# A change to a kernel

A Trainium2 kernel in Tile. Each change is traced through the code before it is run; then its result is given, and at the end why.

## The inputs

From the reference program:

~~~python
D_MODEL = 1024
BATCH = 1
SEQ = 512
DEPTH = 1
D_MIX = D_MODEL
N_GROUPS = 4
GROUP_W = D_MIX // N_GROUPS
A_HEADS = 4
A_QK_DIM = GROUP_W // A_HEADS // 2
A_V_DIM = 2 * A_QK_DIM
B_HEADS = 4
B_HEAD_DIM = GROUP_W // B_HEADS
MOBA_BLOCK = 256
MOBA_TOPK = 3
C_HEADS = 4
C_V_DIM = GROUP_W // C_HEADS
C_K_DIM = C_V_DIM // 2
GLA_RANK = 16
GLA_TAU = 16.0
GLA_CHUNK = 64
D_WIDTH = GROUP_W
D_BLOCKS = 4
D_BLOCK_DIM = D_WIDTH // D_BLOCKS
CONV_W = 4
LRU_C = 8.0
N_EXPERTS = 32
TOP_K = 4
D_FF = D_MODEL
SWIGLU_ALPHA = 1.702
SWIGLU_LIMIT = 7.0
MOE_BLOCK = 128
Q_BLOCK = 128
EPS = 1e-6
A_Q = A_HEADS * 2 * A_QK_DIM
A_K = A_HEADS * 2 * A_QK_DIM
A_V = A_HEADS * A_V_DIM
B_Q = GROUP_W
B_K = GROUP_W
B_V = GROUP_W
C_Q = C_HEADS * C_K_DIM
C_K = C_HEADS * C_K_DIM
C_V = C_HEADS * C_V_DIM
C_G = GLA_RANK
C_R = C_HEADS * C_V_DIM
D_X = D_WIDTH
D_G = D_WIDTH
D_IN = A_Q + A_K + A_V + B_Q + B_K + B_V + C_Q + C_K + C_V + C_G + C_R + D_X + D_G
~~~

The reference program's inputs, by name, type and shape:

~~~text
x: float32 [1, 512, 1024]
c: float32 [1, 1024]
ada_w: float32 [1, 1024, 6144]
ada_b: float32 [1, 6144]
norm1_g: float32 [1, 1024]
norm2_g: float32 [1, 1024]
w_in: float32 [1, 1024, 2832]
w_out: float32 [1, 1024, 1024]
a_q_gain: float32 [1, 32]
a_k_gain: float32 [1, 32]
a_lam_q1: float32 [1, 32]
a_lam_k1: float32 [1, 32]
a_lam_q2: float32 [1, 32]
a_lam_k2: float32 [1, 32]
a_out_gain: float32 [1, 64]
b_q_gain: float32 [1, 64]
b_k_gain: float32 [1, 64]
c_w_g2: float32 [1, 16, 128]
c_b_g: float32 [1, 128]
c_out_gain: float32 [1, 64]
d_conv_w: float32 [1, 4, 256]
d_conv_b: float32 [1, 256]
d_w_a: float32 [1, 4, 64, 64]
d_b_a: float32 [1, 256]
d_w_x: float32 [1, 4, 64, 64]
d_b_x: float32 [1, 256]
d_lambda: float32 [1, 256]
router_w: float32 [1, 1024, 32]
router_b: float32 [1, 32]
exp_w_up: float32 [1, 32, 1024, 2048]
exp_b_up: float32 [1, 32, 2048]
exp_w_down: float32 [1, 32, 1024, 1024]
exp_b_down: float32 [1, 32, 1024]
~~~

## The kernel

This version passes the check below. Parts that the changes do not touch are left out, as marked.

~~~python
import contextlib
import numpy as np
import concourse.bacc as bacc
import concourse.bass as bass
import concourse.tile as tile
from concourse import mybir
from concourse.bass_utils import run_bass_kernel_spmd
F32 = mybir.dt.float32
F32R = mybir.dt.float32r
BF16 = mybir.dt.bfloat16
U32 = mybir.dt.uint32
I32 = mybir.dt.int32
AF = mybir.ActivationFunctionType
OP = mybir.AluOpType
AX = mybir.AxisListType
PSUM = bass.MemoryType.PSUM
S, D, E, FF = 512, 1024, 32, 1024
# ... lines 18 to 35 left out
def consts():
# ... lines 37 to 44 left out
    ii = i[None]
# ... lines 46 to 77 left out
def layout(inp):
    f = lambda n: np.asarray(inp[n])
    r = {}
    r["x"] = np.ascontiguousarray(f("x")[0].reshape(4, 128, D).transpose(1, 0, 2))
    ada = f("ada_w")[0].reshape(2, 4, 128, 6, 4, 2, 128)
    a1 = ada[:, :, :, 0:2].transpose(4, 0, 2, 1, 5, 3, 6).reshape(8, 128, 2048)
    a0 = ada[:, :, :, 0:2, 0].transpose(4, 2, 0, 1, 3, 5).reshape(2, 128, 2048)
    r["ada1"] = np.concatenate([a0, a1[2:]], 0)
    ada2 = f("ada_w")[0].reshape(8, 128, 6, 2, 512)[:, :, 2:6]
    r["ada2"] = np.ascontiguousarray(ada2.transpose(2, 3, 1, 0, 4).reshape(8, 128, 8, 512))
    r["adab2"] = np.ascontiguousarray(f("ada_b")[0][2048:].reshape(1, 4096))
    w_in = f("w_in")[0].reshape(8, 128, -1)
    for g, names in GROUPS:
        r["w" + g] = np.ascontiguousarray(w_in[:, :, group_cols(names)].transpose(1, 0, 2))
    r["wout"] = np.ascontiguousarray(f("w_out")[0].reshape(8, 128, D).transpose(1, 0, 2))
    r["rw"] = np.ascontiguousarray(f("router_w")[0].reshape(8, 128, E).transpose(1, 0, 2))
    r["wg2"] = np.ascontiguousarray(f("c_w_g2")[0])
    bd = np.zeros((128, 2, 2, 128), np.float32)
    for a, n in enumerate(("d_w_a", "d_w_x")):
# ... lines 97 to 101 left out
    pc = np.zeros((128, NPCOL), np.float32)
# ... lines 103 to 105 left out
    col = lambda v: np.asarray(v).reshape(-1, 128).T
# ... lines 107 to 110 left out
    for n, s in (("aqg", "a_q_gain"), ("akg", "a_k_gain"), ("bqg", "b_q_gain"), ("bkg", "b_k_gain"), ("aog", "a_out_gain"),
                 ("cog", "c_out_gain")):
        v = f(s)[0]
        put(n, np.tile(v, 128 // v.size)[:, None])
    put("cbg", col(f("c_b_g")[0]))
    cw = f("d_conv_w")[0]
    put("convw", cw.reshape(4, 2, 128).transpose(2, 1, 0).reshape(128, 8))
# ... lines 118 to 121 left out
    put("alam", np.broadcast_to(np.concatenate([f("a_lam_q1")[0], f("a_lam_q2")[0], f("a_lam_k1")[0], f("a_lam_k2")[0]]), (128, 128)))
# ... lines 123 to 125 left out
    put("rb", np.broadcast_to(f("router_b")[0], (128, 32)))
# ... lines 127 to 129 left out
class Arena:
    def __init__(self, pool, name, n, dt):
        self.tiles = [pool.tile([128, 4096], dt, name=f"{name}{i}") for i in range(n)]
        self.freed = [[0] * 8 for _ in range(n)]
# ... lines 134 to 138 left out
    def alloc(self, nslots, key=None, short=False):
        best = None
        for a, fr in enumerate(self.freed):
            if a >= self.own and not short:
                continue
            for s in range(0, 8 - nslots + 1):
# ... lines 145 to 148 left out
                while size < 8:
# ... lines 150 to 156 left out
        if best is None:
            raise MemoryError(f"arena full: {sum(f is None for fr in self.freed for f in fr)} slots used, want {nslots}; live {[(k, v[2]) for k, v in self.live.items()]}")
        _, a, s = best
# ... lines 160 to 162 left out
        self.live[key] = (a, s, nslots)
        self.peak = max(self.peak, sum(f is None for fr in self.freed for f in fr))
        return ap
    def free(self, key):
        a, s, n = self.live.pop(key)
        self.clock += 1
        for i in range(s, s + n):
            self.freed[a][i] = self.clock
def bc(ap, shape):
    return ap.broadcast_to(list(shape))
SHORT = {"acx", "diag", "xs", "junk", "xnT", "ada", "hk", "w1r", "xb", "bd", "cq", "ck", "xc", "rg", "ig", "th", "sgt", "la", "hh", "gT", "lz", "gg", "bb",
         "eb", "qi", "kU", "kUn", "Sst", "hr", "X", "F", "atd", "at", "atx", "cv", "lateC", "osq", "oC", "gr", "dg", "dgg", "aq", "ak"}
class Mem:
    def __init__(self, pool, nf, nr):
        self.F = Arena(pool, "af", nf, F32)
        self.R = Arena(pool, "ar", nr, F32R)
        self.where = {}
    def extend(self, pool, name, n, dt, stay=True):
        ar = self.R if dt == F32R else self.F
        ar.tiles += [pool.tile([128, 4096], dt, name=f"{name}{i}") for i in range(n)]
        ar.freed += [[0] * 8 for _ in range(n)]
# ... lines 184 to 187 left out
        assert all(f is not None for fr in ar.freed[-n:] for f in fr), "tiles in use"
        del ar.tiles[-n:], ar.freed[-n:]
        ar.own = min(ar.own, len(ar.tiles))
    def __call__(self, key, shape, dt=F32):
        n = int(np.prod(shape[1:]))
        ar = self.R if dt == F32R else self.F
        assert key not in self.where, key
        ap = ar.alloc((n + 511) // 512, key, key.rstrip("0123456789") in SHORT)[:, :n]
        self.where[key] = ar
        if len(shape) > 2:
            names = "abcd"[:len(shape) - 1]
            ap = ap.rearrange(f"p ({' '.join(names)}) -> p {' '.join(names)}", **dict(zip(names[:-1], shape[1:-1])))
        return ap
    def free(self, *keys):
# ... lines 202 to 224 stand in the diff
    def add(self, gen, start=0.0, speed=1.0):
        self.live.append([gen, start, speed, None])
    def done(self, name):
        self.flags[name] = self.cur[1]
    def run(self):
        while self.live:
            ready = [x for x in self.live if x[3] is None or x[3] in self.flags]
            assert ready, [x[3] for x in self.live]
            at = lambda x: max(x[1], self.flags.get(x[3], 0.0))
            x = self.cur = min(ready, key=at)
            x[1], x[3] = at(x), None
            try:
                r = next(x[0])
            except StopIteration:
# ... lines 239 to 245 left out
ET = mybir.EngineType
ORD = {ET.PE, ET.DVE, ET.Activation, ET.Pool}
MORD = ((0, 2, 1, 3), (2, 1, 0, 3), (3, 0, 2, 1), (0, 3, 2, 1), (2, 0, 1, 3), (0, 2, 3, 1))
PORD = (("BQ", "BK", "CRDG"), ("BQ", "CRDG", "BK"), ("CRDG", "BQ", "BK"))
SPEED = dict(gd=0.587, gc=2.041, projs=0.642, cd=0.596, a=0.724, b=0.157, mod0=7.028, mod2=0.281, out=0.162, route=1.95, first=1.4)
OPT = dict(pin=2, gx=10, old=1, po=1, hp=4, sp=5, am1=1, am2=0, pe=6, wt=4, m_g1=0, m_sc2=0, m_sh2=0, m_g2=1, mord=4, db=2, gw=0, rt=12.125, st=4.73)
def emit_pre(nc, tc, I, O, P, M, switch):
    dma = nc.sync.dma_start
    V, A, G, T = nc.vector, nc.scalar, nc.gpsimd, nc.tensor
    act = A.activation
    free = M.free
    M.F.oldest = bool(OPT["old"])
    TABLES = "natural_log_exp_and_others"
    gates = P.tile([128, 4, E], F32, name="gates")
    posm = P.tile([128, 4, E], F32, name="posm")
    counts = P.tile([128, E], F32, name="counts")
    cst = P.tile([128, NEARLY], F32, name="cst")
    ident, ones, iota = (cst[:, i * 128:(i + 1) * 128] for i in range(3))
    hm = cst[:, 384:388]
    res = dict(gates=gates, posm=posm, counts=counts, ident=ident, ones=ones, iota=iota)
    class Ring:
        def __init__(self, key, n, shape, dt=F32):
            self.b = [M(f"{key}{i}", shape, dt) for i in range(n)]
            self.keys = [f"{key}{i}" for i in range(n)]
# ... lines 270 to 273 left out
        def free(self):
            free(*self.keys)
    with tc.tile_pool(name="pre", bufs=1) as pool:
        def t(name, shape, dt=F32, bufs=None):
            return pool.tile(shape, dt, name=name, bufs=bufs)
        cnt = [0, 0]
        A.preload_act_table_set(TABLES)
        pcol = t("pcol", [128, NPCOL])
        dma(pcol, I["pcol"])
        pc = lambda n, i=None, k=1: pcol[:, PCOL[n][0]:PCOL[n][0] + PCOL[n][1]] if i is None else pcol[:, PCOL[n][0] + i:PCOL[n][0] + i + k]
        dma(cst, I["cst"][:, :NEARLY])
        xs = M("xs", [128, 4, D])
        adar = Ring("ada", 6, [128, 2048])
        for tt in range(4):
            dma(xs[:, tt], I["x"][:, tt])
        aws = [adar()]
        dma(aws[0], I["ada1"][0])
        cond = t("cond", [128, 8])
        ec = t("ec", [128, 8])
        act(ec, pc("c"), AF.Exp, scale=-1.0)
        V.tensor_scalar(ec, ec, 1.0, None, op0=OP.add)
# ... lines 295 to 297 left out
        G.memset(epsc, EPS)
        def rsq(out, in_, scale):
            act(out, in_, AF.Ln, scale=scale, bias=epsc)
            act(out, out, AF.Exp, scale=-0.5)
        def split(src, H, L, pool_eng=0):
            A.copy(H, src)
            (G if pool_eng else V).tensor_tensor(L, src, H.bitcast(F32), op=OP.subtract)
# ... lines 305 to 307 left out
        def qk_norm(bank, pt, blk, dim, gain, key):
            o, sq = M(key, [128, 512]), sqr()
# ... lines 310 to 316 left out
        with tc.tile_pool(name="pp", bufs=1, space=PSUM) as psp:
            ps = lambda tag="s": psp.tile([128, 512], F32, name="ps_" + tag, bufs={"acc": 4, "s": 3, "t": 1}[tag])
            ms = t("ms", [128, 4])
            rs = t("rs", [128, 4])
# ... lines 321 to 323 left out
            for tt in range(4):
                act(junk, xs[:, tt], AF.Square, accum_out=ms[:, tt:tt + 1])
                rsq(rs[:, tt:tt + 1], ms[:, tt:tt + 1], 1.0 / D)
                V.tensor_scalar(diag[:, tt], ident, rs[:, tt:tt + 1], None, op0=OP.mult)
            raws, scs = [], []
            def load_w(ks):
                for k in ks:
                    raws.append(wrr()[:, 0:768])
                    dma(raws[k], I["wG1"][:, k])
            acs = {}
            acr = Ring("acx", 5, [128, 512])
            def mod1(k2, q):
                if k2 > 3:
                    return
                if k2:
                    aws.append(adar())
                    dma(aws[-1], I["ada1"][2 * k2 + q])
                n, w = (4, 512) if k2 else (8, 256)
                if k2 == 0:
                    c = acr()
                    acs[k2] = acs.get(k2, []) + [(c[:, 0:256], c[:, 256:512])]
                elif q == 0:
                    acs[k2] = [(acr(),)]
                for i in range(n):
                    jc = i if k2 == 0 else 4 * q + i
                    a = aws[2 * k2 + q][:, i * w:(i + 1) * w]
                    ac = acs[k2][-1]
# ... lines 351 to 355 left out
            def mod1_end(k2, kks=(0, 1)):
                p = ps("t")
                for a in range(2 * kks[0], 2 * kks[-1] + 2):
                    pair = [x[:, a * 128:(a + 1) * 128] for x in acs[k2][0]] if k2 else [x[:, a % 2 * 128:(a % 2 + 1) * 128] for x in acs[k2][a // 2]]
                    for i, x in enumerate(pair):
                        T.matmul(p[:, a:a + 1], x, ones[:, 0:1], start=i == 0, stop=i == len(pair) - 1)
                for kk in kks:
                    k = 2 * k2 + kk
                    sc = t("sc", [128, 3], bufs=6)
# ... lines 365 to 377 left out
            def prepare(k):
                wH, wL = wHr()[:, 0:768], wLr()[:, 0:768]
                split(raws[k], wH, wL, 1)
                sc, hk = scs[k], hkr()
# ... lines 382 to 396 left out
            with tc.manual_schedule(engines=ORD):
# ... lines 398 to 410 left out
                banks = [ps("acc") for _ in range(4)] + [ps("s") for _ in range(2)]
                for k in range(8):
                    if k in (0, 2, 4):
                        load_w(((2,), (3, 4), (5, 6, 7))[k // 2])
                    wH, wL = prepare(k) if k else w01
# ... lines 416 to 470 left out
            def split_w(raw, n):
                wH, wL = wHr()[:, :n], wLr()[:, :n]
# ... lines 473 to 475 left out
            def proj_T(g, out):
                n = I["w" + g].shape[2]
                nt = n // 128
                banks = [ps("acc") for _ in range(nt)]
                kc, ko = 1024 // n, 512 // n
                for k0 in range(0, 8, kc):
                    rv = wrr().rearrange("p (k n) -> p k n", k=kc)
                    dma(rv, I["w" + g][:, k0:k0 + kc])
                    for k1 in range(0, kc, ko):
                        wH, wL = split_w(rv[:, k1:k1 + ko].rearrange("p k n -> p (k n)"), 512)
# ... lines 486 to 494 left out
            def proj_N(g, out):
                n = I["w" + g].shape[2]
                banks = [ps("acc") for _ in range(4)]
                kc = 1024 // n
                for k0 in range(0, 8, kc):
# ... lines 500 to 502 left out
                    for k1 in range(kn):
                        k = k0 + k1
                        wH, wL = split_w(rv[:, k1], n)
# ... lines 506 to 583 left out
            def gla():
# ... lines 585 to 620 left out
                def level(s):
                    X = M(f"X{s}", [128, 512])
# ... lines 623 to 682 left out
                for tt in range(4):
                    sl = slice(tt * 128, (tt + 1) * 128)
                    at = atr()
                    for X, mk, eng in ((X16, "m16", V), (X8, "m8", G)):
# ... lines 687 to 689 left out
                        pv = p.rearrange("p (h i) -> p h i", h=4)
# ... lines 691 to 794 left out
            def attn_b():
# ... lines 796 to 799 left out
                for j in range(4):
                    for tl in range(2):
# ... lines 802 to 807 left out
                        if j % 2:
                            s = slice(j * 128 - 128, j * 128 + 128)
                            H, L = y_tile(2 + tl) if j == 1 else (yH[2 + tl], yL[2 + tl])
# ... lines 811 to 816 left out
            cols = {n: P.tile([128, 8], F32, name="col_" + n) for n in ("sh2", "sc2")}
            rw2 = t("rw2", [128, 8, E])
            rbc = t("rbc", [128, E])
            def mod2():
                adar = Ring("adb", 2, [128, 2, 512])
                for v, nm in [((0, "g1"), (1, "sh2"), (2, "sc2"), (3, "g2"))[i] for i in MORD[OPT["mord"]]]:
                    if nm in cols:
                        dst = cols[nm]
                    else:
                        dst = rows[nm] = M("row_" + nm, [128, D])
                    for half in range(2):
# ... lines 828 to 831 left out
                        for q in range(4):
                            aw = adar()
                            dma(aw, I["ada2"][v * 2 + half, :, 2 * q:2 * q + 2])
                            for jc in range(2):
                                cs = cond[:, 2 * q + jc:2 * q + jc + 1]
# ... lines 837 to 906 left out
            sg = []
            def gate_d():
# ... lines 909 to 911 left out
                c0 = float(np.sqrt(2.0 / np.pi))
# ... lines 913 to 980 left out
            def wout(ks, pair, banks):
                for k in ks:
                    for hf, w in enumerate(wout_w(k)):
                        for i, tt in enumerate(pair):
                            wout_mm(k, tt, banks[2 * i + hf], w, first=k == 6)
                    yield 2.6
            def wout_last(ks, pair, banks):
                ws = [(k, hf, w) for k in ks for hf, w in enumerate(wout_w(k))]
                for i, tt in enumerate(pair):
                    for k, hf, w in ws:
                        wout_mm(k, tt, banks[2 * i + hf], w, last=k == ks[-1])
                    for hf in range(2):
                        hs = slice(hf * 512, (hf + 1) * 512)
                        V.tensor_tensor(acc[tt][:, hs], banks[2 * i + hf], acc[tt][:, hs], op=OP.add)
                    done(f"x{tt}")
                    yield OPT["st"]
            def out_proj():
                yield "g1"
                yield "yD"
                for tt in (0, 1):
                    acc[tt] = M(f"acc{tt}", [128, D])
                    dma(acc[tt], I["x"][:, tt])
                for rnd, pair in enumerate(((0, 1), (2, 3))):
                    banks = [ps("acc") for _ in range(4)]
                    yield from wout((6, 7), pair, banks)
                    yield "yC"
                    yield from wout((4, 5), pair, banks)
                    if rnd:
                        free(*[f"y{p}{i}" for p in "HL" for i in (4, 5, 6, 7)])
                        res["Pm"] = M("P", [128, 4, 256], F32R)
                    yield "yA"
                    yield from wout((0, 1), pair, banks)
                    yield f"yB{rnd}"
                    if rnd == 0:
                        switch()
                        h2["H"] = res["h2H"] = M("h2H", [128, 4, D], F32R)
                        h2["L"] = res["h2L"] = M("h2L", [128, 4, D], F32R)
                    yield from wout_last((2, 3), pair, banks)
                    if rnd == 0:
                        for tt in (2, 3):
                            acc[tt] = M(f"acc{tt}", [128, D])
                            dma(acc[tt], I["x"][:, tt])
                free("row_g1", *[f"y{p}{i}" for p in "HL" for i in (0, 1, 2, 3)])
                done("out")
            h2 = {}
            def route(tt):
                with tc.high_priority() if tt >= OPT["hp"] else contextlib.nullcontext():
                    a = acc[tt]
                    m2 = ms2[:, tt:tt + 1]
                    act(h2["H"][:, tt], a, AF.Square, accum_out=m2)
                    rsq(m2, m2, 1.0 / D)
                    hT = M("hT", [128, 8, 128])
                    for hf in range(2):
                        p = ps("s")
                        for k4 in range(4):
                            k = hf * 4 + k4
                            T.transpose(p[:, k4 * 128:(k4 + 1) * 128], a[:, k * 128:(k + 1) * 128], ident)
                        dst = hT[:, hf * 4:hf * 4 + 4].rearrange("p a b -> p (a b)")
                        if hf:
                            A.copy(dst, p)
                        else:
                            V.tensor_copy(dst, p)
                    pl = ps("t")
                    for k in range(8):
                        T.matmul(pl[:, 0:E], hT[:, k], rw2[:, k], start=k == 0, stop=k == 7)
                    V.scalar_tensor_tensor(lg[:, tt], pl[:, 0:E], m2, rbc, op0=OP.mult, op1=OP.add)
                    free("hT")
                    oh = t("oh", [128, E, 4], bufs=2)
# ... lines 1049 to 1051 left out
                    V.tensor_tensor(oh, bc(io.unsqueeze(2), (128, E, 4)), bc(ixf[:, tt, 0:4].unsqueeze(1), (128, E, 4)), op=OP.is_equal)
                    V.tensor_reduce(sel[:, tt], oh, axis=AX.X, op=OP.add)
                    V.tensor_copy(selb[:, tt], sel[:, tt])
                    place(tt)
                    act(h2["H"][:, tt], a, AF.Copy, scale=m2)
                    i = V.scalar_tensor_tensor(h2["L"][:, tt], a, m2, h2["H"][:, tt].bitcast(F32), op0=OP.mult, op1=OP.subtract)
                    if tt >= OPT["pin"]:
                        tc.keep_in_program_order(i)
                done(f"r{tt}")
                yield OPT["rt"]
                V.tensor_scalar(e4[:, tt], m8[:, tt, 0:4], m8[:, tt, 0:1], None, op0=OP.subtract)
# ... lines 1063 to 1065 left out
                V.tensor_tensor(oh, oh, bc(e4[:, tt].unsqueeze(1), (128, E, 4)), op=OP.mult)
                V.tensor_reduce(gates[:, tt], oh, axis=AX.X, op=OP.add)
                yield 2.0
            bdR = P.tile([96, D], F32R, name="bdR")
            def load_bdn():
                bdn = M("bdn", [128, D])[0:96]
                for r in (0, 32, 64):
                    dma(bdn[r:r + 32], I["bdn"])
                A.copy(bdR, bdn)
                V.tensor_tensor(bdR[64:96], bdn[64:96], bdR[64:96].bitcast(F32), op=OP.subtract)
                free("bdn")
            def down_bias(tt, bank):
                gT = P.tile([96, 128], F32R, name="gTd", bufs=1)
                p = bank()[0:96, 0:128]
                for r in (0, 32, 64):
                    T.matmul(p[r:r + 32], gates[:, tt], ident, start=True, stop=True)
                A.copy(gT, p)
                V.tensor_tensor(gT[32:64], p[32:64], gT[32:64].bitcast(F32), op=OP.subtract)
                for hf in range(2):
                    hs = slice(hf * 512, hf * 512 + 512)
# ... lines 1086 to 1089 left out
                    G.tensor_tensor(acc[tt][:, hs], acc[tt][:, hs], tmp, op=OP.add)
                    free("tmpd")
                dma(O[tt * 128:(tt + 1) * 128], acc[tt])
                if tt == 0:
                    dma(O[S:S + 128], acc[tt])
                free(f"acc{tt}")
            def place(tt):
                p = ps("t")[:, 0:E]
# ... lines 1098 to 1100 left out
                V.scalar_tensor_tensor(posm[:, tt], p, 1.0, sel[:, tt], op0=OP.add, op1=OP.mult)
                V.tensor_scalar(posm[:, tt], posm[:, tt], -1.0, None, op0=OP.add)
            def routes():
                for tt in range(4):
                    yield f"x{tt}"
                    yield "sc2"
                    yield "sh2"
                    yield from route(tt)
                    if tt == 1:
                        yield "g2"
                        if OPT["db"] == 0:
                            yield "out"
                        load_bdn()
                        for t2 in range(OPT["db"]):
                            down_bias(t2, lambda: ps("t"))
                            yield 3.0
                res["db"] = range(OPT["db"], 4)
                res["down_bias"] = down_bias
# ... lines 1119 to 1134 stand in the diff
            TK.add(gate_d(), 0.0, SP["gd"])
            TK.add(gate_c(), 0.0, SP["gc"])
            TK.add(attn_a(), 0.0, SP["a"])
            TK.add(attn_b(), 0.0, SP["b"])
            TK.add(mod2(), SP["mod0"], SP["mod2"])
            TK.add(out_proj(), 0.0, SP["out"])
            TK.add(routes(), 0.0, SP["route"])
            TK.add(first(), 0.0, SP["first"])
            TK.run()
            res["g2"] = rows["g2"]
            res["cols"] = cols
            pc_ = ps("t")[:, 0:E]
            for tt in range(4):
                T.matmul(pc_, oneb, selb[:, tt], start=tt == 0, stop=tt == 3)
            V.tensor_copy(counts, pc_)
            for r in (wHr, wLr, wrr, sqr):
# ... lines 1151 to 1187 stand in the diff
                for r in (0, 32):
                    dma(yb[i][r:r + 32], I["bup"][:, s])
# ... lines 1190 to 1197 stand in the diff
        M.F.oldest = True
        raw = [M(f"raw{i}", [128, 1024]) for i in range(13)]
        fifo = list(raw)
        NH, NL = 4, 3
# ... lines 1202 to 1293 stand in the diff
            xs = raw[0].rearrange("p (a b) -> p a b", a=8)
            for k in range(8):
                p = ps("m", 2)
                for i, (h, tt) in enumerate([(h, tt) for tt in range(4) for h in (h2H, h2L)]):
                    T.matmul(p[:, 0:128], h[:, tt, k * 128:(k + 1) * 128], Pf[:, tt], start=i == 0, stop=i == 7)
                V.tensor_scalar(xs[:, k], p[:, 0:128], cols["sc2"][:, k:k + 1], cols["sh2"][:, k:k + 1], op0=OP.mult, op1=OP.add)
            g_, idx = slots(lambda tt: Pf[:, tt], lambda tt: gxr[:, 4 * tt:4 * tt + 4])
            hT = raw[1].rearrange("p (a b) -> p a b", a=8)
            n = 0
            for hf in range(2):
                bias = raw[2]
                dma(bias, bc(I["bup"][bass.ds(e, 1), hf * 1024:hf * 1024 + 1024], (128, 1024)))
                bg, bl = ps("u", 4), ps("u", 4)
                for k in range(8):
                    w = raw[3 + n % 4]
                    n += 1
# ... lines 1310 to 1316 stand in the diff
                V.tensor_tensor(l, bl, bias[:, 512:1024], op=OP.add)
                V.tensor_scalar(l, l, 7.0, -7.0, op0=OP.min, op1=OP.max)
                V.scalar_tensor_tensor(l, l, 1.0, g, op0=OP.add, op1=OP.mult)
                V.tensor_tensor(l, l, sg, op=OP.mult)
                p = ps("m", 2)
                for i in range(4):
                    T.transpose(p[:, i * 128:(i + 1) * 128], l[:, i * 128:(i + 1) * 128], ident)
                V.tensor_copy(hT[:, hf * 4:hf * 4 + 4], p.rearrange("p (a b) -> p a b", a=4))
            banks = [ps("d", 2) for _ in range(2)]
            for f in range(8):
                w = raw[3 + n % 4]
                n += 1
                dma(w, I["wexp"][bass.ds(e, 1), 16 + f].rearrange("o p c -> (o p) c"))
                for j, b in enumerate(banks):
                    T.matmul(b, hT[:, f], w[:, j * 512:j * 512 + 512], start=f == 0, stop=f == 7)
# ... lines 1332 to 1388 stand in the diff
        right = [tc.tile_pool(name="x1", bufs=1, side="right")]
        def switch():
            M.shrink(2, F32)
            right[0].__exit__(None, None, None)
            right[0] = tc.tile_pool(name="x2", bufs=1, side="right")
            M.extend(right[0].__enter__(), "xb", 2, F32R)
        M.extend(P, "xg", 1, F32)
        with tc.tile_pool(name="x0", bufs=1) as X:
            M.extend(X, "xf", 1, F32)
            M.extend(right[0].__enter__(), "xa", 2, F32, stay=False)
            res = emit_pre(nc, tc, I, O, P, M, switch)
            M.shrink(1, F32)
        with tc.tile_pool(name="x3", bufs=1) as X:
            M.extend(X, "xr", 1, F32R)
            emit_moe(nc, tc, I, O, P, M, res)
        right[0].__exit__(None, None, None)
def kernel(**inputs):
    arrays = layout(inputs)
    arrays.update(moe_layout(inputs))
    nc = bacc.Bacc("TRN2", target_bir_lowering=False, num_devices=1)
    I = {n: nc.dram_tensor(n, a.shape, mybir.dt.from_np(a.dtype), kind="ExternalInput").ap() for n, a in arrays.items()}
    out = nc.dram_tensor("out", (S + 128, D), F32, kind="ExternalOutput").ap()
    with tile.TileContext(nc) as tc:
        build(nc, tc, I, out)
    r = run_bass_kernel_spmd(nc, [arrays], core_ids=[0])
    return np.ascontiguousarray(r.results[0]["out"][:S]).reshape(1, S, D)
~~~

## The check

Each version is built for the chip and then run in the instruction-level simulator with its race detector on. The run must end, and the outputs must be finite and agree with the reference within bounds. A version can fail by a data race, a semaphore race, a deadlock, NaN or inf, wrong values, a read of memory that it has not written, or a refusal by the build. The simulator fills memory that was never written with NaN and refuses most reads of bytes that still belong to an earlier tile. Tile gives a tile its slot at its first write; tiles of one tag take their slots in the order in which the code first writes them, while other ready work may be reordered; a deadlock over slots is found when the kernel is built.

## Change 1, to the kernel above

~~~diff
--- before.py
+++ after.py
@@ -202,23 +202,23 @@
         for k in keys:
             self.where.pop(k).free(k)
 def select(V, Pm, iota, posm, e, tt):
-    for q in range(2):
-        V.tensor_scalar(Pm[:, tt, q * 128:(q + 1) * 128], iota, posm[:, tt, e + q:e + q + 1], None, op0=OP.is_equal)
-def gather_mm(T, p, k2, h2H, h2L, Pm, tts):
+    for c, s, n in e:
+        V.tensor_scalar(Pm[:, tt, s:s + n], iota[:, 0:n], posm[:, tt, c:c + 1], None, op0=OP.is_equal)
+def gather_mm(T, p, k2, h2H, h2L, Pm, tts, n=256):
     for kk in range(2):
         k = 2 * k2 + kk
         for tt in tts:
             for h in (h2H, h2L):
-                T.matmul(p[:, kk * 256:(kk + 1) * 256], h[:, tt, k * 128:(k + 1) * 128], Pm[:, tt],
+                T.matmul(p[:, kk * 256:kk * 256 + n], h[:, tt, k * 128:(k + 1) * 128], Pm[:, tt, 0:n],
                          start=kk == 0 and tt == 0 and h is h2H, stop=kk == 1 and tt == 3 and h is h2L, skip_group_check=True)
-def gather_end(V, A, E, p, k2, xH, xL, xt, cols):
-    x = xt[k2 % 2]
+def gather_end(V, A, E, p, k2, xH, xL, xt, cols, n=256, split=slice(0, 256)):
     for kk in range(2):
         k = 2 * k2 + kk
-        A.activation(x[:, kk], p[:, kk * 256:(kk + 1) * 256], AF.Identity, scale=cols["sc2"][:, k:k + 1], bias=cols["sh2"][:, k:k + 1])
-    dst = slice(2 * k2, 2 * k2 + 2)
-    V.tensor_copy(xH[:, dst], x)
-    E.tensor_tensor(xL[:, dst], x, xH[:, dst].bitcast(F32), op=OP.subtract)
+        A.activation(xt[:, k, 0:n], p[:, kk * 256:kk * 256 + n], AF.Identity, scale=cols["sc2"][:, k:k + 1], bias=cols["sh2"][:, k:k + 1])
+    if split:
+        dst = slice(2 * k2, 2 * k2 + 2)
+        V.tensor_copy(xH[:, dst, split], xt[:, dst, split])
+        E.tensor_tensor(xL[:, dst, split], xt[:, dst, split], xH[:, dst, split].bitcast(F32), op=OP.subtract)
 class Tasks:
     def __init__(self):
         self.live, self.flags, self.cur = [], {}, None
@@ -1119,16 +1119,16 @@
             def first():
                 yield "out"
                 xH, xL = (res.setdefault(n, M(n, [128, 8, 256], F32R)) for n in ("xH", "xL"))
-                xt = res["xt"] = [M(f"xt{i}", [128, 2, 256]) for i in range(2)]
+                xt = res["xt"] = M("xt", [128, 8, 256])
                 banks = [ps("acc") for _ in range(4)]
                 for tt in range(4):
                     yield f"r{tt}"
-                    select(V, res["Pm"], iota, posm, 0, tt)
+                    select(V, res["Pm"], iota, posm, [(0, 0, 128)], tt)
                     for k2 in range(4):
-                        gather_mm(T, banks[k2], k2, res["h2H"], res["h2L"], res["Pm"], (tt,))
+                        gather_mm(T, banks[k2], k2, res["h2H"], res["h2L"], res["Pm"], (tt,), 128)
                     yield 1.0
                 for k2 in range(4):
-                    gather_end(V, A, G if OPT["gx"] >> k2 & 1 else V, banks[k2], k2, xH, xL, xt, cols)
+                    gather_end(V, A, G if OPT["gx"] >> k2 & 1 else V, banks[k2], k2, xH, xL, xt, cols, 128, slice(0, 128))
             SP = SPEED
             TK.add(projs(), 0.0, SP["projs"])
             TK.add(lru_gla(), 0.0, SP["cd"])
@@ -1151,37 +1151,80 @@
                 r.free()
             free("late")
     return res
-def moe_layout(inp, ne=E):
-    wu = np.asarray(inp["exp_w_up"])[0, :ne]
-    wd = np.asarray(inp["exp_w_down"])[0, :ne]
-    w = np.empty((ne, 24, 128, 1024), np.float32)
-    w[:, 0:16] = wu.reshape(ne, 8, 128, 2, 2, 512).transpose(0, 4, 1, 2, 3, 5).reshape(ne, 16, 128, 1024)
-    w[:, 16:24] = wd.reshape(ne, 8, 128, 1024)
+def moe_layout(inp):
+    wu = np.asarray(inp["exp_w_up"])[0]
+    wd = np.asarray(inp["exp_w_down"])[0]
+    w = np.empty((E, 24, 128, 1024), np.float32)
+    w[:, 0:16] = wu.reshape(E, 8, 128, 2, 2, 512).transpose(0, 4, 1, 2, 3, 5).reshape(E, 16, 128, 1024)
+    w[:, 16:24] = wd.reshape(E, 8, 128, 1024)
     bu = np.asarray(inp["exp_b_up"])[0].reshape(E, 2, 2, 512).transpose(0, 2, 1, 3).reshape(E, 2048)
     eye = np.eye(E, dtype=np.float32)
-    return {"wexp": w, "bup": np.ascontiguousarray(bu), "bdn": np.ascontiguousarray(np.asarray(inp["exp_b_down"])[0]),
-            "selc": np.concatenate([eye, eye], 0),
-            "tid": np.concatenate([np.arange(S, dtype=np.float32).reshape(4, 128).T, S + np.arange(128, dtype=np.float32)[:, None], np.zeros((128, 3), np.float32)], 1),
-            "iota4": np.ascontiguousarray(np.broadcast_to(np.arange(S, dtype=np.float32), (128, S)))}
-def emit_moe(nc, tc, I, O, P, M, res, ne=E):
+    tid = np.zeros((128, TCOL), np.float32)
+    tid[:, 0:4] = np.arange(S).reshape(4, 128).T
+    tid[:, 4] = S + np.arange(128)
+    tid[:, 5:5 + E] = E - 1 - np.arange(E)
+    tid[:, 5] += 1 << 20
+    tid[:64, 5 + E:5 + 2 * E] = np.concatenate([eye, eye], 0)
+    tid[:, 5 + 2 * E:5 + 3 * E] = np.where(np.arange(E) <= NW, 0, 64)
+    return {"wexp": w, "bup": np.ascontiguousarray(bu), "bdn": np.ascontiguousarray(np.asarray(inp["exp_b_down"])[0]), "tid": tid,
+            "iota5": np.ascontiguousarray(np.broadcast_to(np.arange(S + 128, dtype=np.float32), (128, S + 128)))}
+TCOL = 5 + 3 * E
+NW = 15
+JOBS = []
+_w, _p = [(128, (r,)) for r in range(NW + 1)], [(64, (r, r + 1)) for r in range(NW + 1, E, 2)]
+while _w or _p:
+    JOBS += _w[:2] + _p[:1]
+    _w, _p = _w[2:], _p[1:]
+def emit_moe(nc, tc, I, O, P, M, res):
     dma = nc.sync.dma_start
     V, A, G, T = nc.vector, nc.scalar, nc.gpsimd, nc.tensor
     act = A.activation
     gates, posm, ident, ones, iota = (res[n] for n in ("gates", "posm", "ident", "ones", "iota"))
     h2H, h2L, g2, cols = res["h2H"], res["h2L"], res["g2"], res["cols"]
+    counts = res["counts"]
     with tc.tile_pool(name="moe", bufs=1) as pool, tc.tile_pool(name="mps", bufs=1, space=PSUM, reuse_waits="tile") as psp:
         def t(name, shape, dt=F32, bufs=None):
             return pool.tile(shape, dt, name=name, bufs=bufs)
         ps = lambda tag, bufs: psp.tile([128, 512], F32, name="ps_" + tag, bufs=bufs)
         gx = t("gx", [128, 4, E, 4], F32R)
-        tid = t("tid", [128, 8])
+        tid = t("tid", [128, TCOL])
         dma(tid, I["tid"])
-        sel0 = t("sel0", [64, E])
-        dma(sel0, I["selc"])
-        selc = t("selc", [64, E], F32R)
-        V.tensor_copy(selc, sel0)
+        kadd, eye2, more = (tid[:, 5 + i * E:5 + (i + 1) * E] for i in range(3))
         bHL = M("bHL", [128, 2048], F32R)
         yb = [M(f"yb{i}", [128, D]) for i in range(2)]
+        selc = t("selc", [64, E], F32R)
+        sel0 = t("sel0", [64, 1], F32R)
+        V.tensor_copy(sel0, eye2[0:64, 0:1])
+        perm = t("perm", [64, E])
+        ordi = t("ordi", [1, E], I32)
+        cnts = t("cnts", [1, E])
+        posr = t("posr", [128, 4, E])
+        gatr = t("gatr", [128, 4, E])
+        def sort():
+            key, kk, kc = t("key", [128, E]), t("kk", [64, 2, E]), t("kc", [64, 4])
+            V.scalar_tensor_tensor(key, counts, 32.0, kadd, op0=OP.mult, op1=OP.add)
+            V.tensor_tensor(kk[:, 0], key[0:64], eye2[0:64], op=OP.mult)
+            V.tensor_tensor(kk[:, 1], counts[0:64], eye2[0:64], op=OP.mult)
+            V.tensor_reduce(kc[:, 0:2], kk, axis=AX.X, op=OP.add)
+            V.tensor_scalar(kk[:, 0], key[0:64], kc[:, 0:1], None, op0=OP.is_gt)
+            V.tensor_reduce(kc[:, 2:3], kk[:, 0], axis=AX.X, op=OP.add)
+            V.tensor_scalar(perm, iota[0:64, 0:E], kc[:, 2:3], None, op0=OP.is_equal)
+            V.tensor_copy(selc, perm)
+            p = ps("m", 2)
+            T.matmul(p[0:1, 0:E], tid[0:E, 0:1], perm[0:E], start=True, stop=True)
+            T.matmul(p[0:1, E:2 * E], kc[0:E, 1:2], perm[0:E], start=False, stop=True, skip_group_check=True)
+            V.tensor_copy(ordi, p[0:1, 0:E])
+            V.tensor_copy(cnts, p[0:1, E:2 * E])
+        def by_rank(src, dst, T_):
+            T_ = T_[0:E].rearrange("e (a b) -> e a b", a=4)
+            p = ps("m", 2)
+            for tt in range(4):
+                T.matmul(p[0:E, tt * 128:(tt + 1) * 128], src[:, tt], ident, start=True, stop=True)
+            A.copy(T_.rearrange("e a b -> e (a b)"), p[0:E])
+            p = ps("m", 2)
+            for tt in range(4):
+                T.matmul(p[:, tt * E:(tt + 1) * E], T_[:, tt], perm[0:E], start=True, stop=True)
+            V.tensor_copy(dst.rearrange("p a e -> p (a e)"), p[:, 0:4 * E])
         def up_bias():
             for i in range(2):
                 s = slice(i * D, i * D + D)
@@ -1190,8 +1233,8 @@
                 A.copy(bHL[0:64, s], yb[i][0:64])
                 G.tensor_tensor(bHL[32:64, s], yb[i][32:64], bHL[32:64, s].bitcast(F32), op=OP.subtract)
         def fill_gx():
-            A.copy(gx[:, :, :, 0], gates)
-            V.tensor_tensor(gx[:, :, :, 1], gates, gx[:, :, :, 0].bitcast(F32), op=OP.subtract)
+            A.copy(gx[:, :, :, 0], gatr)
+            V.tensor_tensor(gx[:, :, :, 1], gatr, gx[:, :, :, 0].bitcast(F32), op=OP.subtract)
             for tt in range(4):
                 V.tensor_scalar(gx[:, tt, :, 2:4], gx[:, tt, :, 0:2].bitcast(F32), 0.0, tid[:, tt:tt + 1], op0=OP.mult, op1=OP.add)
                 V.tensor_scalar(gx[:, tt, :, 3:4], gx[:, tt, :, 0:1].bitcast(F32), 0.0, 1.0, op0=OP.mult, op1=OP.add)
@@ -1202,92 +1245,142 @@
         wH = [M(f"eH{i}", [128, 1024], F32R) for i in range(NH)]
         wL = [M(f"eL{i}", [128, 1024], F32R) for i in range(NL)]
         state = dict(n=0)
-        def weights(e, c):
+        number = {}
+        def load(r, c):
+            w = fifo.pop(0)
+            fifo.append(w)
+            if r == 0:
+                dma(w, I["wexp"][0, c])
+            else:
+                if r not in number:
+                    number[r] = nc.values_load(ordi[0:1, r:r + 1], engines=(ET.SP,), min_val=0, max_val=E - 1)
+                dma(w, I["wexp"][bass.ds(number[r], 1), c].rearrange("o p c -> (o p) c"))
+            return w
+        def weights(r, c):
             n = state["n"]
-            r, H, L = fifo.pop(0), wH[n % NH], wL[n % NL]
-            fifo.append(r)
-            dma(r, I["wexp"][e, c])
-            A.copy(H, r)
+            w, H, L = load(r, c), wH[n % NH], wL[n % NL]
+            A.copy(H, w)
             eng = G if n % 4 == 2 else V
-            eng.tensor_tensor(L, r, H.bitcast(F32), op=OP.subtract)
+            eng.tensor_tensor(L, w, H.bitcast(F32), op=OP.subtract)
             state["n"] += 1
             return H, L
         Pm, xt, xH, xL = (res[n] for n in ("Pm", "xt", "xH", "xL"))
         hTH = M("hTH", [128, 8, 128], F32R)
         hTL = M("hTL", [128, 8, 128], F32R)
-        gb = [M(f"gb{i}", [128, 512]) for i in range(2)]
-        sb = [M(f"sb{i}", [128, 512]) for i in range(2)]
-        lb = [M(f"lb{i}", [128, 512]) for i in range(2)]
-        def slots(P_of, gx_of):
+        hTF = M("hTF", [128, 8, 128])
+        gsb, lbb = M("gsb", [128, 2, 512]), M("lb", [128, 2, 512])
+        gb, sb = gsb[:, 0], gsb[:, 1]
+        lb = [lbb[:, i] for i in range(2)]
+        def slots(P_of, gx_of, nc_=1):
             p = ps("m", 2)
             for tt in range(4):
-                T.matmul(p[:, 0:4], P_of(tt), gx_of(tt), start=tt == 0, stop=tt == 3)
-            g, i, ii = t("gs", [128, 1], bufs=4), t("if", [128, 2], bufs=4), t("ii", [128, 1], I32, bufs=4)
-            V.tensor_reduce(g, p[:, 0:2], axis=AX.X, op=OP.add)
-            V.tensor_scalar(i[:, 0:1], p[:, 3:4], -1.0, 1.0, op0=OP.mult, op1=OP.add)
-            V.scalar_tensor_tensor(i[:, 1:2], i[:, 0:1], tid[:, 4:5], p[:, 2:3], op0=OP.mult, op1=OP.add)
-            V.tensor_copy(ii, i[:, 1:2])
+                T.matmul(p[:, 0:4 * nc_], P_of(tt), gx_of(tt), start=tt == 0, stop=tt == 3)
+            g, i, ii = t("gs", [128, 1], bufs=4), t("if", [128, 2], bufs=4), [t("ii", [128, 1], I32, bufs=6) for _ in range(nc_)]
+            n = 128 // nc_
+            for q in range(nc_):
+                s, o = slice(q * n, q * n + n), 4 * q
+                V.tensor_reduce(g[s], p[s, o:o + 2], axis=AX.X, op=OP.add)
+                V.tensor_scalar(i[s, 0:1], p[s, o + 3:o + 4], -1.0, 1.0, op0=OP.mult, op1=OP.add)
+                V.scalar_tensor_tensor(i[s, 1:2], i[s, 0:1], tid[s, 4:5], p[s, o + 2:o + 3], op0=OP.mult, op1=OP.add)
+                V.tensor_copy(ii[q][0:n], i[s, 1:2])
             return g, ii
         def add_rows(y, idx):
             G.indirect_dma_start(out=O, out_offset=bass.IndirectOffsetOnAxis(ap=idx, axis=0), in_=y, in_offset=None,
                                  compute_op=OP.add, bounds_check=S + 127, oob_is_err=True)
+        place_of = [0] + [(j + 1) % 2 for j in range(1, len(JOBS))]
         sl = {}
-        def slots2(e):
-            for q in range(2):
-                sl[e + q] = slots(lambda tt: Pm[:, tt, q * 128:(q + 1) * 128], lambda tt: gx[:, tt, e + q])
-        def gather(k2):
+        def slots_of(j):
+            n, rs = JOBS[j]
+            c = place_of[j] * 128
+            sl[j] = slots(lambda tt: Pm[:, tt, c:c + 128], lambda tt: gx[:, tt, rs[0]:rs[0] + len(rs)].rearrange("p r c -> p (r c)"), len(rs))
+        def select_of(js):
+            e = [(r, place_of[j] * 128 + q * JOBS[j][0], JOBS[j][0]) for j in js for q, r in enumerate(JOBS[j][1])]
+            for tt in range(4):
+                select(V, Pm, iota, posr, e, tt)
+        def gather(k2, js):
             p = ps("m", 2)
-            gather_mm(T, p, k2, h2H, h2L, Pm, range(4))
-            gather_end(V, A, V, p, k2, xH, xL, xt, cols)
-        def up(e, hf, after={}):
-            q = e % 2
-            cs = slice(q * 128, (q + 1) * 128)
+            gather_mm(T, p, k2, h2H, h2L, Pm, range(4), 128 * len(js))
+            wide = [place_of[j] * 128 for j in js if JOBS[j][0] == 128]
+            gather_end(V, A, V, p, k2, xH, xL, xt, cols, 128 * len(js), slice(wide[0], wide[-1] + 128) if wide else None)
+        def up(j, hf, after={}):
+            n, rs = JOBS[j]
+            c0 = place_of[j] * 128
+            cs = slice(c0, c0 + 128)
             bg, bl = ps("u", 4), ps("u", 4)
+            pair = ((bg, slice(0, 512)), (bl, slice(512, 1024)))
+            if n == 128:
+                sc = bc(selc[:, rs[0]:rs[0] + 1] if j else sel0, (64, 128))
+            else:
+                sc = t("sc", [64, 128], F32R, bufs=2)
+                V.tensor_copy(sc.rearrange("e (r s) -> e r s", s=n), bc(selc[:, rs[0]:rs[0] + len(rs)].bitcast(F32).unsqueeze(2), (64, len(rs), n)))
+            def bias(first):
+                for b, s in pair:
+                    T.matmul(b, sc, bHL[0:64, hf * 1024 + s.start:hf * 1024 + s.stop], start=first, stop=True, skip_group_check=first)
+            if n < 128:
+                bias(True)
             for k in range(8):
-                H, L = weights(e, hf * 8 + k)
-                for b, s in ((bg, slice(0, 512)), (bl, slice(512, 1024))):
-                    T.matmul(b, xH[:, k, cs], H[:, s], start=k == 0, stop=False)
-                    T.matmul(b, xH[:, k, cs], L[:, s], start=False, stop=False)
-                    T.matmul(b, xL[:, k, cs], H[:, s], start=False, stop=False)
+                if n == 128:
+                    H, L = weights(rs[0], hf * 8 + k)
+                    for b, s in pair:
+                        T.matmul(b, xH[:, k, cs], H[:, s], start=k == 0, stop=False)
+                        T.matmul(b, xH[:, k, cs], L[:, s], start=False, stop=False)
+                        T.matmul(b, xL[:, k, cs], H[:, s], start=False, stop=False)
+                else:
+                    ws = [load(r, hf * 8 + k) for r in rs]
+                    for b, s in pair:
+                        for q, w in enumerate(ws):
+                            T.matmul(b[q * 64:q * 64 + 64], xt[:, k, c0 + q * 64:c0 + q * 64 + 64], w[:, s], start=False, stop=True, skip_group_check=True)
                 for f in after.get(k, ()):
                     f()
-            sc = bc(selc[:, e:e + 1], (64, 128))
-            for b, o in ((bg, 0), (bl, 512)):
-                T.matmul(b, sc, bHL[0:64, hf * 1024 + o:hf * 1024 + o + 512], start=False, stop=True)
-            g, sg, l = gb[hf], sb[hf], lb[hf]
+            if n == 128:
+                bias(False)
+            g, sg, l = gb, sb, lb[hf]
             V.tensor_scalar(g, bg, 7.0, None, op0=OP.min)
             act(sg, g, AF.Sigmoid, scale=1.702)
             V.tensor_scalar(l, bl, 7.0, -7.0, op0=OP.min, op1=OP.max)
             V.scalar_tensor_tensor(l, l, 1.0, g, op0=OP.add, op1=OP.mult)
             V.tensor_tensor(l, l, sg, op=OP.mult)
-        def tr(hf):
+        def tr(j, hf):
             p = ps("m", 2)
             for i in range(4):
                 T.transpose(p[:, i * 128:(i + 1) * 128], lb[hf][:, i * 128:(i + 1) * 128], ident)
             d = slice(hf * 4, hf * 4 + 4)
             pv = p.rearrange("p (a b) -> p a b", a=4)
-            A.copy(hTH[:, d], pv)
-            V.tensor_tensor(hTL[:, d], pv, hTH[:, d].bitcast(F32), op=OP.subtract)
-        def down(e, banks, fs):
+            if JOBS[j][0] == 128:
+                A.copy(hTH[:, d], pv)
+                V.tensor_tensor(hTL[:, d], pv, hTH[:, d].bitcast(F32), op=OP.subtract)
+            else:
+                A.copy(hTF[:, d], pv)
+        def down(j, banks, fs):
+            n, rs = JOBS[j]
             for f in fs:
-                H, L = weights(e, 16 + f)
-                for j, b in enumerate(banks):
-                    s = slice(j * 512, j * 512 + 512)
-                    T.matmul(b, hTH[:, f], H[:, s], start=f == 0, stop=False)
-                    T.matmul(b, hTH[:, f], L[:, s], start=False, stop=False)
-                    T.matmul(b, hTL[:, f], H[:, s], start=False, stop=f == 7)
-        def finish(e, banks):
-            y = yb[e % 2]
-            g, idx = sl.pop(e)
-            for j, b in enumerate(banks):
-                s = slice(j * 512, j * 512 + 512)
+                if n == 128:
+                    H, L = weights(rs[0], 16 + f)
+                    for i, b in enumerate(banks):
+                        s = slice(i * 512, i * 512 + 512)
+                        T.matmul(b, hTH[:, f], H[:, s], start=f == 0, stop=False)
+                        T.matmul(b, hTH[:, f], L[:, s], start=False, stop=False)
+                        T.matmul(b, hTL[:, f], H[:, s], start=False, stop=f == 7)
+                else:
+                    ws = [load(r, 16 + f) for r in rs]
+                    for i, b in enumerate(banks):
+                        s = slice(i * 512, i * 512 + 512)
+                        for q, w in enumerate(ws):
+                            T.matmul(b[q * 64:q * 64 + 64], hTF[:, f, q * 64:q * 64 + 64], w[:, s], start=f == 0, stop=f == 7, skip_group_check=True)
+        def finish(j, banks):
+            n, rs = JOBS[j]
+            y = yb[j % 2]
+            g, idx = sl.pop(j)
+            for i, b in enumerate(banks):
+                s = slice(i * 512, i * 512 + 512)
                 V.scalar_tensor_tensor(y[:, s], b, g, g2[:, s], op0=OP.mult, op1=OP.mult)
-            add_rows(y, idx)
-        def overflow(e, base):
-            dma(pgt, pgd[bass.ds(e, 1)].rearrange("o p c -> (o p) c"))
-            dma(gxt, gxd[bass.ds(e, 1)].rearrange("o p c -> (o p) c"))
+            for q in range(len(rs)):
+                add_rows(y[q * n:q * n + n], idx[q][0:n])
+        def overflow(r, e, base):
+            dma(pgt, pgd[bass.ds(r, 1)].rearrange("o p c -> (o p) c"))
+            dma(gxt, gxd[bass.ds(r, 1)].rearrange("o p c -> (o p) c"))
             V.tensor_copy(gxr, gxt)
-            dma(iot, I["iota4"][:, bass.ds(base, 128)])
+            dma(iot, I["iota5"][:, bass.ds(base, 128)])
             Pf = Pm[:, :, 0:128]
             for tt in range(4):
                 V.tensor_scalar(Pf[:, tt], iot, pgt[:, tt:tt + 1], None, op0=OP.is_equal)
@@ -1310,7 +1403,7 @@
                     dma(w, I["wexp"][bass.ds(e, 1), hf * 8 + k].rearrange("o p c -> (o p) c"))
                     for b, s in ((bg, slice(0, 512)), (bl, slice(512, 1024))):
                         T.matmul(b, xs[:, k], w[:, s], start=k == 0, stop=k == 7)
-                g, sg, l = gb[hf], sb[hf], lb[hf]
+                g, sg, l = gb, sb, lb[hf]
                 V.tensor_tensor(g, bg, bias[:, 0:512], op=OP.add)
                 V.tensor_scalar(g, g, 7.0, None, op0=OP.min)
                 act(sg, g, AF.Sigmoid, scale=1.702)
@@ -1332,57 +1425,63 @@
             for j, b in enumerate(banks):
                 s = slice(j * 512, j * 512 + 512)
                 V.scalar_tensor_tensor(yb[0][:, s], b, g_, g2[:, s], op0=OP.mult, op1=OP.mult)
-            add_rows(yb[0], idx)
+            add_rows(yb[0], idx[0])
         pgt = t("pgt", [128, 4])
         gxt = t("gxt", [128, 16])
         gxr = t("gxr", [128, 16], F32R)
         iot = t("iot", [128, 128])
         dbank = {}
-        for e in range(ne):
-            up(e, 0, {3: [lambda: tr(1)]} if e else {1: [up_bias]})
-            if e == 0:
+        last = len(JOBS) - 1
+        for j in range(last + 1):
+            up(j, 0, {3: [lambda: tr(j - 1, 1)]} if j else {1: [up_bias]})
+            if j == 0:
+                sort()
+                by_rank(posm, posr, lb[1])
+                by_rank(gates, gatr, gb)
                 fill_gx()
-                slots2(0)
+                slots_of(0)
                 for tt in res["db"]:
                     res["down_bias"](tt, lambda: ps("m", 2))
                 fifo += [M(f"raw{i}", [128, 1024]) for i in range(13, 16)]
-            if e:
-                down(e - 1, dbank[e - 1], range(4, 8))
-                finish(e - 1, dbank[e - 1])
-            after = {3: [lambda: tr(0)]}
-            if e % 2 and e + 1 < ne:
-                for tt in range(4):
-                    select(V, Pm, iota, posm, e + 1, tt)
+            if j:
+                down(j - 1, dbank[j - 1], range(4, 8))
+                finish(j - 1, dbank[j - 1])
+            after = {3: [lambda: tr(j, 0)]}
+            new = [i for i in (j + 1, j + 2) if i <= last] if j % 2 == 0 else []
+            if new:
+                select_of(new)
                 for k2 in range(4):
-                    after.setdefault(2 * k2 + 1, []).append(lambda k2=k2: gather(k2))
-            up(e, 1, after)
-            dbank[e] = [ps("d", 2) for _ in range(2)]
-            down(e, dbank[e], range(0, 4))
-            if e % 2 and e + 1 < ne:
-                slots2(e + 1)
-        tr(1)
-        down(ne - 1, dbank[ne - 1], range(4, 8))
-        finish(ne - 1, dbank[ne - 1])
+                    after.setdefault(2 * k2 + 1, []).append(lambda k2=k2: gather(k2, new))
+            up(j, 1, after)
+            dbank[j] = [ps("d", 2) for _ in range(2)]
+            down(j, dbank[j], range(0, 4))
+            for i in new:
+                slots_of(i)
+        tr(last, 1)
+        down(last, dbank[last], range(4, 8))
+        finish(last, dbank[last])
         cnt = t("cnt", [1, E + 1])
         cnti = t("cnti", [1, E + 1], I32)
-        V.tensor_copy(cnt[:, 0:E], res["counts"][0:1])
+        V.tensor_tensor(cnt[:, 0:E], cnts, more[0:1], op=OP.add)
         V.tensor_reduce(cnt[:, E:E + 1], cnt[:, 0:E], axis=AX.X, op=OP.max)
         V.tensor_copy(cnti, cnt)
         pgd = nc.dram_tensor("posm_scratch", [E, 128, 4], F32, kind="Internal").ap()
         gxd = nc.dram_tensor("gx_scratch", [E, 128, 16], F32, kind="Internal").ap()
+        M.free("xt")
         pg = M("pg", [128, 512])[:, 0:128].rearrange("p (e a) -> p e a", a=4)
         gxo = M("gxo", [128, 512]).rearrange("p (e a c) -> p e a c", a=4, c=4)
-        V.tensor_copy(pg, posm.rearrange("p a e -> p e a"))
         for tt in range(4):
+            V.tensor_tensor(pg[:, :, tt], posr[:, tt], more, op=OP.add)
             V.tensor_copy(gxo[:, :, tt], gx[:, tt].bitcast(F32))
         dma(pgd.rearrange("e p c -> p e c"), pg)
         dma(gxd.rearrange("e p c -> p e c"), gxo.rearrange("p e a c -> p e (a c)"))
-        most = nc.values_load(cnti[0:1, E:E + 1], min_val=0, max_val=S)
+        most = nc.values_load(cnti[0:1, E:E + 1], min_val=0, max_val=S + 64)
         with tc.If(most > 128):
-            with tc.For_i(0, ne, 1) as e:
-                ce = nc.values_load(cnti[0:1, bass.ds(e, 1)], min_val=0, max_val=S)
+            with tc.For_i(0, E, 1) as r:
+                ce = nc.values_load(cnti[0:1, bass.ds(r, 1)], min_val=0, max_val=S + 64)
+                e = nc.values_load(ordi[0:1, bass.ds(r, 1)], min_val=0, max_val=E - 1)
                 with tc.For_i(128, ce, 128) as base:
-                    overflow(e, base)
+                    overflow(r, e, base)
 def build(nc, tc, I, O):
     with tc.tile_pool(name="persist", bufs=1) as P:
         M = Mem(P, 5, 3)
~~~

### Trace

1. Hunks in order.
 - `select`, `gather_mm`, `gather_end`: a column list, a width `n`, and one `xt` [128,8,256] instead of two [128,2,256]; PSUM bank columns `kk*256 : kk*256+n`.
 - `first`: only columns 0:128 of `Pm`, `xt`, `xH`, `xL`.
 - `moe_layout`: `tid` is 101 columns wide, `iota5` has 640 columns, `selc` input is gone; `JOBS` is new.
 - `emit_moe` head: `sort`, `by_rank`, new tiles `perm`, `ordi`, `cnts`, `posr`, `gatr`, `sel0`; tag `m` banks.
 - Loads by a register index from `ordi`; `gsb`, `lb`, `hTF`; `slots` for pairs; `up`, `tr`, `down`, `finish` by job.
 - Tail: counts and positions by rank, shifted by `more`; overflow takes `r` and `e`.

2. `JOBS`. Ranks 0..15 are 128 wide (16 jobs), ranks 16..31 form 8 pairs of 64. The loop takes two wide and one pair, so there are 24 jobs, with pairs at j = 2, 5, ..., 23. `place_of` gives 0, 0, 1, 0, 1, ...: odd j at 0, even j above 0 at 1. At even j `new` is (j+1, j+2), thus places 0 and 1. At j=22 it is only (23), place 0, and `128 * len(js)` is 128. Every job is selected once, and the last trip is consistent.

3. Which columns are split? For (1,2), `wide` is [0], slice(0,128). For (3,4), both, slice(0,256). For (5,6), slice(128,256). For (23), None, and `if split` skips. A pair reads only `xt`, a wide job only `xH`/`xL`; each has its columns written.

4. Does the gather inside `up(j, 1)` overwrite operands still needed? `gather(k2)` runs at k = 2*k2+1 and writes k slices 2*k2 and 2*k2+1, after the matmuls of those k in the last half. At j=0 it overwrites place 0 of job 0, at j=2 place 1 of the pair; both are read for the last time just before. The accesses are issued in that order, so Tile orders write after read. Closed.

5. PSUM flags in `gather_mm` with n=128. The one start is at kk=0, tt=0, h2H. The Trainium skill's PSUM page says `first_mm` clears the whole 2 KiB bank in the written quadrants, so columns 256:384 overwrite at their first write and accumulate after. `first` spreads tt over tasks but uses separate banks per k2. Correct.

6. Pairs in `up`. `bias(True)` writes all 128 partitions and 512 columns with start. Sixteen matmuls per bank then add into `b[0:64]` and `b[64:128]` with start=False. In `down`, start at f=0 occurs for q=0 and q=1. Could q=1's start clear q=0's bits? The same page makes the region bank times written quadrants; partitions 64:128 are quadrants 2 and 3. No. Output start 64 is a legal column tile, and both operands are F32.

7. `sort`. Keys are counts*32 + 31-e, and expert 0 gets 2^20 more; the largest is about 2^20 + 16415, below 2^24, so exact and distinct. `counts` is the same on every partition, so kc[:,0] is each partition's own key by `eye2`, kc[:,1] its count, kc[:,2] its rank. `kk[:, 0]` is overwritten only after the reduce read it. Rank 0 is expert 0, agreeing with `sel0`, the direct load of `wexp[0]` and the posm column used in `first`. `perm` covers rows 0:64, so `selc` picks the high and low bias rows.

8. `ordi` and `cnts`: tid[0:32, 0] is 0..31, so the first matmul gives the expert of each rank. The second has start=False on columns 32:64, whose bits the first start cleared; it overwrites. Values are exact integers.

9. `by_rank`. Four matmuls against `ident` write all 512 columns of p[0:32]; each start clears only bits, and nothing accumulates. The copy fills `T_`, then four K=32 matmuls give [128 tokens, 32 ranks]. Scratch `lb[1]` is next written by `up(0, 1)`, and `gb` has been read by `up(0, 0)` already; both are ordered through the tiles. `slots_of(0)` comes after `fill_gx`, which reads `gatr`. No unwritten read.

10. `slots` for a pair: eight columns from gx[:, tt, r:r+2]; row block q reads columns 4q..4q+3. Operands of each operation start at 0 or 64 together, except `V.tensor_copy(ii[q][0:n], i[s, 1:2])`, which reads from 64 and writes at 0. It has one input, so the skill's two-input quadrant hazard does not apply; both are whole-quadrant starts. Only `idx[q][0:n]` is read. Empty slots go to rows S+p, so indices inside one scatter are unique, and the two scatters into `O` are ordered by Tile.

11. Slots for `ii`: at most four are live (jobs j, j+1, j+2 with one pair among them), against 6; `gs` and `if` have at most three against 4. `sc` has two buffers, written and used in program order. No slot cycle appears.

12. Indexed loads. `ordi` is written in the j=0 trip before `load(1, ...)` in j=1. The values go to SP, which issues the DMA, and the ds form is the one already in `overflow`. There are 31 short-lived registers on SP; the Trainium skill does not state a register limit, and uses of each rank end within two trips.

13. F arena: 5+1 own tiles remain after the shrinks, 48 slots. Before the extra raws: yb 4, row_g2 2, raw 26, xt 4, hTF 2, gsb 2, lb 2, acc2/acc3 4 = 46, plus tmpd 1 = 47. Afterwards acc leaves and raw13..15 add 6: 48. Exactly full; `M.free("xt")` precedes `pg` and `gxo`. The sum fits, but whether the free slots are adjacent rests on allocator lines left out, as does whether `xt` avoids the tile removed by `M.shrink(1, F32)`. The R arena is unchanged at 48.

14. Bytes per partition: arenas 12 x 16384 = 196608. Persist tiles visible: 512+512+128+1568+64+4096+512 = 7392, with cst taken at 388 columns or little more. The moe pool was about 3712; tid +384, sel0 -96, perm, ordi, cnts +384, posr and gatr +1024, key, kk, kc +416, sc +1024, ii +64 make about 6912. Total 210912 against about 212,800. It fits by about 2 KiB, with the width of cst unseen.

15. Overflow. For ranks of 16 and above, posr+64 puts position 64 at 128, and unselected -1 becomes 63, never matched. The largest base is 512, reading iota5 to 640, its width. `idx[0]` matches the list now returned, and `e` comes from `ordi[r]` for weights and bias. Complete coverage of tokens.

16. Weighing. Values, flags, orders and lifetimes all close. The riskiest new access is the pair's read of `xt` while the next gather writes it; the `2 * k2 + 1` key with Tile's ordering closes it. What remains is space: an exactly full arena and about 2 KiB of SBUF, a build refusal if fragmentation intervenes. The forecast is a pass.

Verdict before the run: it passes the check (chance of passing: 75 in 100).

### Result

The version passed the check. It also gave the right result on a Trainium2 chip.

## Why change 1 passed

A near version read memory that it had not written, or went out of bounds:

~~~text
RuntimeError: Attempt to read data for sbuf tensor selc_3054 (id: 125) accessed memory that's potentially conflicting with
  - caus_511 (line 278, 
~~~

From that version to this one:

~~~diff
--- before.py
+++ after.py
@@ -1194,4 +1194,6 @@
         yb = [M(f"yb{i}", [128, D]) for i in range(2)]
         selc = t("selc", [64, E], F32R)
+        sel0 = t("sel0", [64, 1], F32R)
+        V.tensor_copy(sel0, eye2[0:64, 0:1])
         perm = t("perm", [64, E])
         ordi = t("ordi", [1, E], I32)
@@ -1307,4 +1309,14 @@
             bg, bl = ps("u", 4), ps("u", 4)
             pair = ((bg, slice(0, 512)), (bl, slice(512, 1024)))
+            if n == 128:
+                sc = bc(selc[:, rs[0]:rs[0] + 1] if j else sel0, (64, 128))
+            else:
+                sc = t("sc", [64, 128], F32R, bufs=2)
+                V.tensor_copy(sc.rearrange("e (r s) -> e r s", s=n), bc(selc[:, rs[0]:rs[0] + len(rs)].bitcast(F32).unsqueeze(2), (64, len(rs), n)))
+            def bias(first):
+                for b, s in pair:
+                    T.matmul(b, sc, bHL[0:64, hf * 1024 + s.start:hf * 1024 + s.stop], start=first, stop=True, skip_group_check=first)
+            if n < 128:
+                bias(True)
             for k in range(8):
                 if n == 128:
@@ -1318,13 +1330,9 @@
                     for b, s in pair:
                         for q, w in enumerate(ws):
-                            T.matmul(b[q * 64:q * 64 + 64], xt[:, k, c0 + q * 64:c0 + q * 64 + 64], w[:, s], start=k == 0, stop=False, skip_group_check=True)
+                            T.matmul(b[q * 64:q * 64 + 64], xt[:, k, c0 + q * 64:c0 + q * 64 + 64], w[:, s], start=False, stop=True, skip_group_check=True)
                 for f in after.get(k, ()):
                     f()
-            sc = bc(selc[:, rs[0]:rs[0] + 1], (64, 128))
-            if n < 128:
-                sc = t("sc", [64, 128], F32R, bufs=2)
-                V.tensor_copy(sc.rearrange("e (r s) -> e r s", s=n), bc(selc[:, rs[0]:rs[0] + len(rs)].bitcast(F32).unsqueeze(2), (64, len(rs), n)))
-            for b, o in ((bg, 0), (bl, 512)):
-                T.matmul(b, sc, bHL[0:64, hf * 1024 + o:hf * 1024 + o + 512], start=False, stop=True, skip_group_check=True)
+            if n == 128:
+                bias(False)
             g, sg, l = gb, sb, lb[hf]
             V.tensor_scalar(g, bg, 7.0, None, op0=OP.min)
~~~

The easiest place to break is the first bias product. Job 0 runs `up(0, 0)` before `sort()`, because its caller issues `sort()` only afterwards under `if j == 0:`. `V.tensor_copy(selc, perm)` stands in `sort()`, so `selc` has no written bytes when job 0's first half ends.

What keeps it right is `bc(selc[:, rs[0]:rs[0] + 1] if j else sel0, (64, 128))`, with `V.tensor_copy(sel0, eye2[0:64, 0:1])` issued at the head, after `dma(tid, I["tid"])`. The value fits: `tid[:, 5] += 1 << 20` makes expert 0 rank 0, so its column holds a one at rows 0 and 32, the high and low bias rows, and zero elsewhere. Later jobs follow `sort()` and may read `selc`.

The near version took `sc = bc(selc[:, rs[0]:rs[0] + 1], (64, 128))` for every wide job, job 0 included. Its message names a read of tensor `selc_3054` whose bytes conflict with `caus_511`, an earlier tile. The message does not print the reading instruction, but the only reads of `selc` that the code issues before `sort()` are job 0's two bias matmuls in `up(0, 0)`. The rule, a refused read of bytes still owned by an earlier tile, is the checker's and shows in the message. That version also ordered the pairs' bias last; no run isolates that edit.

The trace in hindsight. The forecast was right. Steps 2 to 11 give sound reasons, and the recounts hold: 24 jobs, 48 slots in each arena, 210912 of about 212,800 bytes as estimated.

The gap is the risk that the near version met. Step 7 checks that `sel0` has the right value for rank 0, and step 9 ends with "No unwritten read", but neither sets `up(0, 0)` against the later `sort()`. Step 16 names the pair's read of `xt` instead.

Steps 13 and 14 rested on allocator lines left out and an assumed width of `cst`; step 7 on the unseen `oneb`, step 12 on an unstated register limit. The pass settles the doubts over space and registers for this build. `overflow` values are not shown to have run.

To carry over. When a table becomes computed at run time inside a software-pipelined loop, list each read of it in the first trip that is issued before the computation, and check that such a read uses a separately written operand with the same value.
